# A change to a kernel

A Trainium2 kernel in raw Bass. Each change is traced through the code before it is run; then its result is given, and at the end why.

## The inputs

From the reference program:

~~~python
D_MODEL = 1024
BATCH = 1
SEQ = 128
DEPTH = 1
DEC_BATCH = 1
DEC_SEQ = 1024
PAST_LEN = 128
GRID_W = 64
ML_HEADS = 4
ML_DK = 128
ML_DV = 128
ML_WIDTH = ML_HEADS * ML_DV
HG_HEADS = 4
HG_DK = 128
HG_DV = 128
HG_WIDTH = HG_HEADS * HG_DV
AT_HEADS = 8
AT_KV_HEADS = 2
AT_GROUP = AT_HEADS // AT_KV_HEADS
AT_HD = 64
AT_WIDTH = AT_HEADS * AT_HD
N_BRANCH = 3
BRANCH_W = ML_WIDTH
FFN_HIDDEN = -(-8 * D_MODEL // (3 * 256)) * 256
CHUNK = 64
Q_BLOCK = 128
ROPE_THETA = 10000.0
EPS = 1e-6
IN_SIZES = (ML_HEADS * ML_DK, ML_HEADS * ML_DK, ML_WIDTH, ML_WIDTH, 2 * 2 * ML_HEADS,
            HG_HEADS * HG_DK, 2 * HG_HEADS * HG_DK, HG_WIDTH, HG_WIDTH,
            AT_HEADS * AT_HD, AT_KV_HEADS * AT_HD, AT_KV_HEADS * AT_HD, N_BRANCH * D_MODEL)
IN_COLS = 2 * ML_HEADS * ML_DK + 2 * ML_WIDTH + 4 * ML_HEADS + 3 * HG_HEADS * HG_DK + 2 * HG_WIDTH + (AT_HEADS + 2 * AT_KV_HEADS) * AT_HD + N_BRANCH * D_MODEL
~~~

The reference program's inputs, by name, type and shape:

~~~text
x_prompt: float32 [1, 128, 1024]
x_sample: float32 [1, 1024, 1024]
c: float32 [1, 1024]
cache_k: float32 [1, 1, 128, 2, 64]
cache_v: float32 [1, 1, 128, 2, 64]
state_ml_C: float32 [1, 1, 2, 4, 128, 128]
state_ml_n: float32 [1, 1, 2, 4, 128]
state_ml_m: float32 [1, 1, 2, 4]
state_hg_S: float32 [1, 1, 2, 4, 128, 128]
c_ctx: float32 [1024]
w_ada: float32 [1, 1024, 6144]
b_ada: float32 [1, 6144]
norm1_g: float32 [1, 1024]
norm2_g: float32 [1, 1024]
w_in: float32 [1, 1024, 8464]
ml_gate_b: float32 [1, 2, 2, 4]
ml_norm_g: float32 [1, 512]
hg_lb_logits: float32 [1, 2, 512]
hg_norm_g: float32 [1, 512]
q_norm_g: float32 [1, 64]
k_norm_g: float32 [1, 64]
w_branch: float32 [1, 3, 512, 1024]
w_out: float32 [1, 1024, 1024]
w_ffn_in: float32 [1, 1024, 5632]
w_ffn_out: float32 [1, 2816, 1024]
final_g: float32 [1024]
~~~

## The kernel

This version passes the check below. Parts that the changes do not touch are left out, as marked.

~~~python
from contextlib import ExitStack
import concourse.bass as bass
import numpy as np
from concourse import mybir
F32 = mybir.dt.float32
F32R = mybir.dt.float32r
I32 = mybir.dt.int32
BF16 = mybir.dt.bfloat16
ALU = mybir.AluOpType
ACT = mybir.ActivationFunctionType
AX = mybir.AxisListType
P = 128
# ... lines 13 to 16 left out
NT = T // P
# ... lines 18 to 22 left out
AH, KV, HD = 8, 2, 64
# ... lines 24 to 50 left out
class Phase:
# ... lines 52 to 59 left out
    def sb(self, name, shape, dt=F32):
        return self.stack.enter_context(self.nc.sbuf_tensor(f"{self.tag}_{name}", shape, dt))
    def sem(self, name):
        handle = self.nc.alloc_semaphore(f"{self.tag}_{name}")
# ... lines 64 to 69 left out
        self.eng, self.sem, self.n = eng, sem, 0
# ... lines 71 to 101 left out
def front(nc, g):
    io, ps = g.io, g.ps
# ... lines 104 to 108 left out
    with Phase(nc, "prj") as ph:
        both = ph.sb("fst", [P, 2 * T])
# ... lines 111 to 127 left out
        grow = g.grow
# ... lines 129 to 213 left out
        def _(sp):
            def load(u, src, width):
# ... lines 216 to 223 left out
            def weights(b):
                for s, u in enumerate(UW[b]):
                    load(u, w_source(b, s), 4 * blk_width(b))
# ... lines 227 to 247 left out
            for b in range(1, TB):
# ... lines 249 to 255 left out
                for a in BLOCKS.get(b, ()):
                    for s, u in enumerate(UA[a]):
                        load(u, io["w_ada"][4 + a][:, 4 * s:4 * s + 4, :].rearrange("p k n -> p (k n)"), UNIT)
# ... lines 259 to 279 left out
            for q in range(4):
                sp.dma_start(g.gate_rows[:, 512 * q:512 * q + 512], grow[32 * q:32 * q + 2, :]).then_inc(grow_out, 16)
# ... lines 282 to 284 left out
            for f in range(NFQ):
                if f + 2 < NFQ:
                    weights(TB + f + 2)
                if f == LF:
                    sp.wait_ge(x_mm, at_mm(f, 1, 1))
                    fill.load(sp, 2)
# ... lines 291 to 301 left out
            fill.load(sp, 2)
# ... lines 303 to 306 left out
        def _(gp):
            gp.memset(g.ident[:], 0.0).then_inc(pool, 1)
            gp.memset(half[:], -0.5).then_inc(pool, 1)
            gp.wait_ge(pool, 1)
            gp.affine_select(out=g.ident[:], in_=g.ident[:], compare_op=ALU.not_equal, fill=1.0,
# ... lines 312 to 325 left out
        def _(pe):
            def turn(n):
# ... lines 328 to 338 left out
                    bank = n % 4
                    if n >= 4:
                        pe.wait_ge(turn_ev, n - 3)
                for i in range(nt):
                    mm = pe.transpose(ps[:, bank, i * P:(i + 1) * P], xt[:, t0 + i, k * P:(k + 1) * P], g.ident[:])
                mm.then_inc(turned, 1)
            def gate_step(n, k, tiles):
                pe.wait_ge(h_split, nth(n, k))
                for i in tiles:
                    mm = three_passes(pe, ps[:, BANK0[i], 0:WK], [x[:, k, i * P:i * P + P] for x in g.h],
                                      [x[0][:, k * WK:k * WK + WK] for x in w], k == 0, k == KD - 1)
                    if k == KD - 1:
                        mm.then_inc(t_mm, 1)
            def ada_product(n):
                pe.wait_ge(ada_in[n], 16)
                if n >= 2:
                    pe.wait_ge(row_done, n - 1)
                ada_rows(pe, g, ROWS[n % 2], ada[n]).then_inc(row_mm, 1)
            def ada_columns(n):
                pe.wait_ge(row_done, n + 1)
                ada_turn(pe, g, COLS, ADA[n], tst[n % 2]).then_inc(col_mm, 1)
            def tile(b, i):
                if i == 0:
                    pe.wait_ge(lo_done, w_count(UW[b][-1]))
                n = NT * (b - 1) + i
                bank = n % 6
                pe.wait_ge(t_ev, NT - 2 + min(n, 2) + max(n - 5, 0))
                width = blk_width(b)
                for k in range(KD):
                    mm = three_passes(pe, ps[:, bank, 0:width], [x[:, k, i * P:i * P + P] for x in g.h],
                                      [x[b % 2][:, k * width:k * width + width] for x in w], k == 0, k == KD - 1)
                mm.then_inc(t_mm, 1)
                if i == NT - 1:
                    pe.sem_inc(blk_done, 1)
            def gate_turn(j):
                if j == 0:
                    pe.wait_ge(mg_done, 2 * NT)
                    pe.wait_ge(t_ev, NT)
                if j >= 2:
                    pe.wait_ge(g_taken, j - 1)
                for t in range(3):
                    mm = pe.transpose(ps[0:GR, 6 + j % 2, t * P:t * P + P], mg[:, 3 * (j // 2) + t, j % 2, :], g.ident[:])
                mm.then_inc(g_mm, 1)
            def product(a, s):
                u = UA[a][s]
                pe.wait_ge(raw_in[u % NR], 16 * (u // NR + 1))
                if s == 0:
                    if a == 0:
                        pe.wait_ge(g_taken, 6)
                    else:
                        pe.wait_ge(arow_done, a)
                for k in range(4):
                    r = slice(32 * k, 32 * k + 32)
                    mm = pe.matmul(ps[r, 7, :], g.sc[:, 4 * s + k, :], raw[u % NR][:, 512 * k:512 * k + 512], start=s == 0, stop=s == 1)
                mm.then_inc(ada_used, 1)
            def gather(a):
                pe.wait_ge(arow_done, a + 1)
                if a < 4:
                    ada_turn(pe, g, COLS, a, arow).then_inc(turn_mm, 1)
                else:
                    pe.wait_ge(col_done, 1)
                    q = 32 * (a - 4)
                    pe.matmul(ps[q:q + 2, 6, :], g.sel[:], arow, start=True, stop=True).then_inc(sum_mm, 1)
            pe.wait_ge(ident_done, 1)
            pe.wait_ge(rows_in, 80)
# ... lines 404 to 412 stand in the diff
            for n in range(4, 8):
                turn(n)
            keep_awake(6)
            ada_product(0)
            for n in range(8, 12):
                turn(n)
            ada_product(1)
            ada_columns(0)
            for n in range(12, 16):
                turn(n)
            ada_columns(1)
            keep_awake(16)
            pe.wait_ge(turn_ev, 2 * KD)
            pe.wait_ge(lo_done, w_count(UW[0][-1]))
            for k in range(KH):
                gate_step(0, k, (0,))
            ada_product(2)
            for k in range(KH):
                gate_step(1, k, (1, 2, 3, 4))
            ada_columns(2)
            ada_product(3)
# ... lines 434 to 439 stand in the diff
                gate_step(1, k, (1, 2, 3, 4))
                turn(14 + k)
            pe.wait_ge(mod_done, 2)
            pe.wait_ge(t_ev, 1)
            for k in range(KD):
                gate_step(2, k, (5, 6))
                if k < 2:
                    turn(22 + k)
            for i in (7, 8):
                pe.wait_ge(t_ev, i - 5)
                for k in range(KD):
                    gate_step(2, k, (i,))
            pe.sem_inc(blk_done, 1)
            for i in range(NT):
                tile(1, i)
                if i in (1, 3, 5):
                    gate_turn(i - 1)
                    gate_turn(i)
            for i in range(NT):
                tile(2, i)
            for b in range(3, TB):
                for i in range(NT):
                    tile(b, i)
                    for h, a in enumerate(BLOCKS.get(b, ())):
                        if i == 2 * h:
                            product(a, 0)
                            product(a, 1)
                        if i == 2 * h + 1:
                            gather(a)
            READY = {2: x_kept, 5: x_u2, 6: c22}
            FREED = {0: c11, 1: x_u1, 3: c21, 4: c12}
            SPLIT = {"t2": 1, "t3": 2, "t4": 3, "t1": 4}
            for f in range(NFQ):
                for n, name in enumerate(ORDER):
                    pe.wait_ge(x_lo, 7 * f + n + 1)
                    if f == 0 and name in SPLIT:
                        pe.wait_ge(t_lo, SPLIT[name])
                    if f == 0 and n == 0:
                        pe.wait_ge(t_ev, NT * TB)
                    if f == 0 and n == 3:
                        pe.wait_ge(sum_done, 4)
                    for q, (lo_, hi_) in enumerate(Q):
                        if n in READY:
                            pe.wait_ge(READY[n], 2 * f + q + 1)
                        elif f:
                            pe.wait_ge(FREED[n], 2 * f + q - 1)
                        for k in range(KH):
                            mm = three_passes(pe, ps[:, BANK[n][q], 0:hi_ - lo_], [x[:, k * P:k * P + P] for x in weight_of(f, n)],
                                              [x[:, lo_:hi_] for x in token_rows(name, k)],
                                              k == 0 and n not in CONTINUES, k == KH - 1, n in CONTINUES)
                        mm.then_inc(x_mm, 1)
            pe.wait_ge(c21, 2 * NFQ)
            pe.wait_ge(sum_done, 4)
            fill.multiply(pe, 1)
            pe.wait_ge(c12, 2 * NFQ)
            pe.wait_ge(kept_in, 32)
            fill.multiply(pe, 1)
        @block.scalar
        def _(act):
            def square(i):
                if i:
                    act.wait_ge(squared, i)
                act.activation(junk, xt[:, i, :], ACT.Square, accum_out=ss[:, i:i + 1]).then_inc(squared, 1)
            def keep_turn(n):
# ... lines 504 to 655 left out
        def _(v):
# ... lines 657 to 682 left out
            def rows_out(a):
# ... lines 684 to 686 left out
                v.tensor_tensor(grow[q:q + 2, :], ps[q:q + 2, 6, :], brow[q:q + 2, :], ALU.add).then_inc(sum_done, 1)
# ... lines 688 to 728 left out
            v.tensor_reduce(g.sel[:], g.ident[:].rearrange("p (j c) -> p c j", c=32)[:, 0:2, :], AX.X, ALU.add).then_inc(sel_done, 1)
# ... lines 730 to 913 left out
class Fill:
    def __init__(self, nc, hs, g, rows):
        sb = lambda name, shape, dt=F32: hs.enter_context(nc.sbuf_tensor(f"fill_{name}", shape, dt))
        with nc.sbuf_tensor("fill_rows", [98, 512], F32) as g.grow:
# ... lines 918 to 937 left out
        self.at = {"PE": 0, "ACT": 0, "DVE": 0, "SP": 0}
# ... lines 939 to 941 left out
        self.at[who] = min(lo + n, most)
# ... lines 943 to 945 left out
    def load(self, sp, n):
# ... lines 947 to 978 left out
    def multiply(self, pe, n):
        for _ in range(n):
# ... lines 981 to 1006 left out
def mlstm(nc, g):
    io, ps = g.io, g.ps
# ... lines 1009 to 1011 left out
    with Phase(nc, "mls") as ph:
# ... lines 1013 to 1032 left out
        sem = {n: ph.sem(n) for n in ("const", "r6", "wsl", "mol", "mask", "misc", "cols", "dx", "wsx", "qw", "smm", "pw",
                                      "kt", "kw", "cmm", "st", "omm", "dve", "y", "sq", "ss", "ms", "rstd", "yn", "ytm",
                                      "yte", "yout", "cout")}
# ... lines 1036 to 1041 left out
        def _(sp):
            gate = lambda h, lo, hi: g.gate_dram[h, lo:hi, :].rearrange("r t -> (r t)")
            def early(h):
# ... lines 1045 to 1049 left out
                for dst, src in ((ub[s][:].rearrange("p d t -> p (d t)"), gate(h, 0, 2).partition_broadcast(P)),
                                 (q[s][:], feat(R_MQ)), (k[s][:], feat(R_MK)), (va[s][:, :, 0:DK], tok(C_MV)),
                                 (decb[s][:], g.decay_dram[h].rearrange("d n -> (d n)").partition_broadcast(P)),
# ... lines 1053 to 1060 left out
            def late(h):
                if h:
                    sp.wait_ge(sem["omm"], 6 * h)
                sp.dma_start(wsb[:].rearrange("p d t -> p (d t)"), gate(h, 2, 4).partition_broadcast(P)).then_inc(sem["wsl"], 16)
# ... lines 1065 to 1069 left out
            with nc.allow_non_contiguous_dma(reason="one norm weight for a partition"):
# ... lines 1071 to 1073 left out
                for h in range(HEADS):
# ... lines 1075 to 1077 left out
                    fill.load(sp, 3)
# ... lines 1079 to 1081 left out
        def _(gp):
# ... lines 1083 to 1103 left out
        def _(pe):
            def scores(h, n):
# ... lines 1106 to 1114 left out
                for j in range(3):
                    c = slice(n * TH + j * P, n * TH + j * P + P)
                    mm = pe.transpose(ps[:, TR, j * P:(j + 1) * P], k[s][:, c], g.ident[:])
                mm.then_inc(sem["kt"], 1)
            def begin(h):
# ... lines 1120 to 1122 left out
                for j in range(NT):
                    mm = pe.transpose(ps[:, CT, 6 * j:6 * j + 6], r6[:, j * P:(j + 1) * P], g.ident[0:6, 0:6])
# ... lines 1125 to 1142 left out
            def work(h):
# ... lines 1144 to 1176 left out
                for t in range(NT):
                    mm = pe.transpose(ps[:, CA + t // 3, t % 3 * P:t % 3 * P + P], y[:, t, :], g.ident[:])
# ... lines 1179 to 1185 left out
        def _(act):
# ... lines 1187 to 1245 left out
        def _(v):
# ... lines 1247 to 1325 left out
def hgrn(nc, g):
    io, ps = g.io, g.ps
    LEVELS = 8
    OUT = (4, 5, 6)
    with Phase(nc, "hgr") as ph:
# ... lines 1331 to 1347 left out
        sem = {n: ph.sem(n) for n in ("const", "mask", "hfl", "gates", "ini", "lmm", "pc", "upd", "far", "diag", "ktm", "kte",
                                      "smm", "dve", "ynext", "ynext_hi", "ynext_lo", "omm", "sq", "ss", "ms", "rstd", "yn", "ytm", "yte", "yout", "cout", "st")}
# ... lines 1350 to 1362 left out
        def _(sp):
            def load(h):
# ... lines 1365 to 1380 left out
            with nc.allow_non_contiguous_dma(reason="one norm weight for a partition"):
                sp.wait_ge(g.mls_y, 16 * HEADS)
                load_f(0)
                load(0)
                fill.load(sp, 2)
                sp.dma_start(mask[:], io["hg_mask"]).then_inc(sem["mask"], 16)
                load_f(1)
                load(1)
                sp.dma_start(g.first_y[1][:].bitcast(F32), g.y_dram[0:4 * P, 0:TH].rearrange("(k p) n -> p k n", p=P)
                             ).then_inc(sem["ynext"], 16)
                for h in range(HEADS):
                    fill.load(sp, 3)
# ... lines 1393 to 1395 left out
                    if h + 2 < HEADS:
                        load_f(h + 2)
                        load(h + 2)
# ... lines 1399 to 1404 left out
        def _(gp):
# ... lines 1406 to 1421 left out
        def _(pe):
# ... lines 1423 to 1446 left out
            def work(h):
# ... lines 1448 to 1480 left out
                def turn(m):
# ... lines 1482 to 1488 left out
                    for j in range(3):
                        c = slice((first + j) * P, (first + j) * P + P)
                        mm = pe.transpose(ps[:, m % 2, j * P:j * P + P], kp[:, d, c], g.ident[:])
# ... lines 1492 to 1530 left out
                for t in range(NT):
                    mm = pe.transpose(ps[:, OUT[t // 3], t % 3 * P:t % 3 * P + P], hg[s][:, t, :], g.ident[:])
# ... lines 1533 to 1543 left out
        def _(act):
# ... lines 1545 to 1607 left out
        def _(v):
# ... lines 1609 to 1708 left out
def attention(nc, g):
    io, ps = g.io, g.ps
    NK = NT + 1
    H1 = HD + 1
    H2 = 2 * HD + 1
    G = AH // KV
    QS = HD ** -0.5
    TRIO, SLOTS = 3, 4
    LASTG = (LAT // P) * NT // TRIO - 1
    LAST = LAT // P - 1
    fill = g.fill
    with Phase(nc, "att") as ph:
        ph.sems += fill.sems + [g.last_y] + g.rest_y
        kt = [ph.sb(f"kt{n}", [P, KV, NK * P], F32R) for n in ("hi", "lo")]
        ptc = ph.sb("ptc", [P, AH * P])
        y = ph.sb("y", [P, AH, HD])
        kn = ph.sb("kn", [P, NT, KV, HD])
        with ExitStack() as later:
            over = lambda name, shape, dt=F32: later.enter_context(nc.sbuf_tensor(f"att_{name}", shape, dt))
            pt = [over(f"pt{i}", [P, KV, G * P]) for i in range(4)]
            trio = [over(f"trio{i}", [P, KV, G * P]) for i in range(2)]
        k2 = ph.sb("k2", [P, NT, KV, HD])
        kr = ph.sb("kr", [P, NK, KV, HD])
        kpart = [ph.sb("kparthi", [P, NK, KV, 2 * HD], F32R), ph.sb("kpartlo", [P, NK, KV, H1], F32R)]
        va = ph.sb("va", [P, NK, KV, H1])
        unit, zero = ph.sb("unit", [P, NK, KV]), ph.sb("zero", [P, G, 1])
        kss, kms, krs, khalf = (ph.sb(n, [P, NT * KV]) for n in ("kss", "kms", "krs", "khalf"))
        grow = ph.sb("grow", [P, 2, HD])
        tab = ph.sb("tab", [P, NT - 1, 2, HD // 2])
        qtab = ph.sb("qtab", [P, NT - 1, 4, HD // 2])
        r1, r2 = ph.sb("r1", [P, NT - 1, KV, HD // 2]), ph.sb("r2", [P, NT - 1, KV, HD // 2])
        q = ph.sb("q", [P, AH, HD])
        q2, qn, qr = (ph.sb(n, [P, AH, HD]) for n in ("q2", "qn", "qr"))
        u1, u2 = ph.sb("u1", [P, AH, HD // 2]), ph.sb("u2", [P, AH, HD // 2])
        qss, qms, qrs = (ph.sb(n, [P, AH]) for n in ("qss", "qms", "qrs"))
        qpart = [ph.sb(f"qpart{i}", [P, G, H2], F32R) for i in range(KV)]
        qt, qm = ([[ph.sb(f"{n}{s}{i}", [P, G * P], F32R) for i in range(KV)] for s in range(2)] for n in ("qt", "qm"))
        prc = g.hole
        ones, spread = ph.sb("ones", [P, 32]), ph.sb("spread", [P, G, HD])
        rs = ph.sb("rs", [P, KV, P])
        mxc, rsc = ph.sb("mxc", [P, AH]), ph.sb("rsc", [P, AH])
        yt = [ph.sb(f"yt{i}", [P, G, P]) for i in range(2)]
        STAGES = 6
        with ExitStack() as later:
            trio += [later.enter_context(nc.sbuf_tensor(f"att_trio{i}", [P, KV, G * P], F32)) for i in range(2, SLOTS)]
        b0st = [ph.sb(f"b0st{i}", [P, TH]) for i in range(STAGES)]
        names = ("load qload const knd kpow kout ktm kte qd qpow rope cpart qtm qte csmm cmx cex cptm cpte comm cdone "
                 "part s1 mx ptm pte s2 ex duo pv paired sums rc spread norm evict yout0 yout1 kv dve mly mlw mlhi b0w b0yh b0wh b0yl b0wl b0mm b0ev b0out0 b0out1 b0out2 b0out3 b0out4 b0out5 b1lo")
        sem = {n: ph.sem(n) for n in names.split()}
        g.att_y = [sem["yout0"], sem["yout1"]]
        for x in g.att_y:
            ph.sems.remove(x)
        block = ph.block()
        PT, ST, OB = 3, 4, 7
        def held(n):
            b, r = divmod(n, TRIO)
            return trio[b % SLOTS] if r == TRIO - 1 else pt[b % 2 * 2 + r]
        SHIFTS = range(0, 3)
        def turn(i, k):
            if i == 0:
                return (0, 1, 3, 5)[k]
            return 4 * i + (0, 2, 3, 5 if i < LAST else 4)[k]
        branch_unit = lambda u: (4 * (u // 12) + u % 4, u % 12 // 4)
        @block.sync
        def _(sp):
            tok = lambda c, w: g.tok_dram[:, c:c + w].rearrange("(t p) v -> p t v", p=P)
            def branch_w():
                sp.wait_ge(fill.lo, fill.tiles)
                sp.dma_start(g.wraw[:, 0:2048], io["w_branch"][0]).then_inc(sem["b0w"], 16)
            with nc.allow_non_contiguous_dma(reason="rows of 64 values"):
                sp.wait_ge(g.last_y, 16 * HEADS)
                fill.landed(sp)
                sp.dma_start(kn[:].rearrange("p t h d -> p t (h d)"), tok(C_AK, KV * HD)).then_inc(sem["load"], 16)
                sp.dma_start(kr[:, 8].rearrange("p h d -> p (h d)"), io["cache_k"]).then_inc(sem["load"], 16)
                sp.dma_start(grow[:].rearrange("p a d -> p (a d)"), io["qk_g"].partition_broadcast(P)).then_inc(sem["load"], 16)
                sp.dma_start(tab[:], io["rope"]).then_inc(sem["load"], 16)
                branch_w()
                sp.dma_start(q[:].rearrange("p h d -> p (h d)"), g.tok_dram[0:P, C_AQ:C_AQ + AH * HD]).then_inc(sem["qload"], 16)
                for kv in range(KV):
                    src = g.tok_dram[:, C_AV + kv * HD:C_AV + kv * HD + HD]
                    sp.dma_start(va[:, 0:8, kv, 0:HD], src[CTX:T, :].rearrange("(t p) v -> p t v", p=P)).then_inc(sem["kv"], 16)
                    sp.dma_start(va[:, 9, kv, 0:HD], src[0:CTX, :]).then_inc(sem["kv"], 16)
                    sp.dma_start(va[:, 8, kv, 0:HD], io["cache_v"][:, kv * HD:kv * HD + HD]).then_inc(sem["kv"], 16)
            sp.wait_ge(sem["qd"], 4)
            sp.dma_start(q[:].rearrange("p h d -> p (h d)"), g.tok_dram[P:2 * P, C_AQ:C_AQ + AH * HD]).then_inc(sem["qload"], 16)
            sp.wait_ge(sem["kpow"], 3)
            sp.dma_start(g.outs["k"], kn[:, 0].rearrange("p h d -> p (h d)")).then_inc(sem["kout"], 16)
            sp.dma_start(g.outs["v"], g.tok_dram[0:CTX, C_AV:C_AV + KV * HD]).then_inc(sem["kout"], 16)
            def queries_in(n):
                sp.wait_ge(sem["qd"], 4 * n)
                sp.dma_start(q[:].rearrange("p h d -> p (h d)"),
                             g.tok_dram[n * P:n * P + P, C_AQ:C_AQ + AH * HD]).then_inc(sem["qload"], 16)
            def rows_out(s):
                sp.dma_start(g.y_dram[2 * 4 * P:, s * P:s * P + P].rearrange("(t p) n -> p t n", p=P), yt[s % 2][:]).then_inc(sem[f"yout{s % 2}"], 16)
            queries_in(2)
            queries_in(3)
            sp.wait_ge(sem["pte"], 3)
            rows_out(0)
            queries_in(4)
            for i in range(LAST + 1):
                if i + 5 < NT:
                    queries_in(i + 5)
                sp.wait_ge(sem["norm"], i + 1)
                rows_out(i + 1)
                if i == 3:
                    sp.wait_ge(sem["b0mm"], 24)
                    for k in range(4):
                        sp.dma_start(g.ys0[:, 4 + k, :].bitcast(F32), g.y_dram[(4 + k) * P:(5 + k) * P, :]).then_inc(sem["mly"], 16)
                    for b in range(2):
                        sp.dma_start(g.wraw[:, 2048 * b:2048 * b + 2048], io["w_branch"][1 + b]).then_inc(sem["mlw"], 16)
            sp.wait_ge(sem["kout"], 32)
        @block.gpsimd
        def _(gp):
            gp.memset(khalf[:], -0.5).then_inc(sem["const"], 1)
            gp.memset(va[:, :, :, HD:H1], 1.0).then_inc(sem["const"], 1)
            gp.memset(ones[:], 1.0).then_inc(sem["const"], 1)
            gp.wait_ge(sem["const"], 1)
            gp.wait_ge(sem["knd"], 3)
            gp.tensor_tensor(krs[:], kms[:], khalf[:], ALU.pow).then_inc(sem["kpow"], 1)
            def inverse_norm(n):
                gp.wait_ge(sem["qd"], 4 * n + 3)
                gp.tensor_tensor(qrs[:], qms[:], khalf[:, 0:AH], ALU.pow).then_inc(sem["qpow"], 1)
            def rope(n, e):
                gp.wait_ge(sem["qd"], 4 * n + 4 + 4)
                x = qn[:].rearrange("p h (d e) -> p h d e", e=2)
                o = qr[:].rearrange("p h (d e) -> p h d e", e=2)
                w = lambda c: qtab[:, n, c, :].unsqueeze(1).broadcast_to([P, AH, HD // 2])
                a, b = (0, 1) if e == 0 else (2, 3)
                gp.tensor_tensor(u1[:], x[:, :, :, 0], w(a), ALU.mult).then_inc(sem["rope"], 1)
                gp.tensor_tensor(u2[:], x[:, :, :, 1], w(b), ALU.mult).then_inc(sem["rope"], 1)
                gp.wait_ge(sem["rope"], 6 * n + 3 * e + 2)
                gp.tensor_tensor(o[:, :, :, e], u1[:], u2[:], ALU.subtract if e == 0 else ALU.add).then_inc(sem["rope"], 1)
                gp.wait_ge(sem["rope"], 6 * n + 3 * e + 3)
            def add_trio(n, split=None):
                a, b, c = (held(TRIO * n + x) for x in range(TRIO))
                gp.wait_ge(sem["duo"], n + 1)
                gp.tensor_tensor(b[:], b[:], a[:], ALU.add).then_inc(sem["paired"], 1)
                gp.wait_ge(sem["paired"], 2 * n + 1)
                gp.wait_ge(sem["pv"], n + 1)
                if split is not None and split[0] <= LAST:
                    gp.wait_ge(sem["part"], 2 * split[0] + split[1] + 1)
                gp.tensor_tensor(c[:], c[:], b[:], ALU.add).then_inc(sem["paired"], 1)
            inverse_norm(0)
            for n in range(2):
                inverse_norm(n + 1)
                for e in range(2):
                    rope(n, e)
            inverse_norm(3)
            for i in range(LAST + 1):
                if i:
                    add_trio(3 * i - 1, (i + 1, 1))
                if i + 2 <= LAST:
                    rope(i + 2, 0)
                add_trio(3 * i)
                if i + 2 <= LAST:
                    rope(i + 2, 1)
# ... lines 1865 to 1867 left out
        def turn_queries(pe, kv, bank):
            for a in range(G):
                mm = pe.transpose(ps[:, bank, a * P:a * P + P], qpart[kv][:, a, 1:H2].bitcast(F32), g.ident[:])
            return mm
        def turn_shifts(pe, kv, bank):
            for a in range(G):
                mm = pe.transpose(ps[0:H1, bank, a * P:a * P + P], qpart[kv][:, a, 0:H1].bitcast(F32), g.ident[:])
            return mm
        @block.tensor
        def _(pe):
# ... lines 1878 to 1906 left out
            for part in range(2):
                rows = (P, H1)[part]
                for kv in range(KV):
                    for t0, nt in ((0, 4), (4, 4), (8, 2)):
                        if n >= 6:
                            pe.wait_ge(sem["kte"], n - 5)
                        for t in range(nt):
                            mm = pe.transpose(ps[0:rows, n % 6, t * P:t * P + P],
                                              kpart[part][:, t0 + t, kv, :].bitcast(F32), g.ident[:])
# ... lines 1916 to 1930 left out
            def context_turns():
                pe.wait_ge(sem["cex"], 8)
                for c in range(AH):
                    mm = pe.transpose(ps[:, 4 + c // G, c % G * P:c % G * P + P], prc[:, c * P:c * P + P], g.ident[:])
# ... lines 1935 to 1943 left out
            def context_output():
                pe.wait_ge(sem["cdone"], 1)
                pe.wait_ge(sem["pte"], 2)
                for t in range(4):
                    mm = pe.transpose(ps[:, PT, t * P:t * P + P], y[:, 2 * t:2 * t + 2, :].rearrange("p h d -> p (h d)"), g.ident[:])
# ... lines 1949 to 2101 left out
        def _(act):
# ... lines 2103 to 2155 left out
                    if b >= SLOTS and r == 2:
                        act.wait_ge(sem["sums"], (b - SLOTS) // TRIO + 1)
                    if b == 2 and r == 2:
                        for s in range(STAGES):
                            act.wait_ge(sem[f"b0out{s}"], 16 * 24 // STAGES)
                u = 2 * n + kv
                act.wait_ge(sem["s2"], u + 1)
                act.activation(held(n)[:, kv, :], ps[:, ST + u % 3, :], ACT.Exp, scale=QS).then_inc(sem["ex"], 1)
            def output(i):
                act.wait_ge(sem["pv"], 3 * i + 3)
                if i:
                    act.wait_ge(sem[f"yout{(i + 1) % 2}"], 16 * ((i - 1) // 2 + 1))
                act.activation(yt[(i + 1) % 2][:].rearrange("p t n -> p (t n)"), ps[:, OB, :], ACT.Copy).then_inc(sem["evict"], 1)
            def tile(i):
                more = i < LAST
                shifts(i, 1)
                for m in range(2 * NT):
                    if more and m == 4:
                        queries(i + 1, 1)
                    if more and m == 11:
                        shifts(i + 1, 0)
                    exponentials(i, m // KV, m % KV)
                    if i >= LAST - 1 and m in (6, 13, 17):
                        ahead(3 * (i - LAST + 1) + (6, 13, 17).index(m))
                if i + 2 <= LAST:
                    queries(i + 2, 0)
                output(i)
            def ahead(n):
                if n == 0:
                    act.wait_ge(sem["mly"], 64)
                if n == 4:
                    act.wait_ge(sem["mlw"], 32)
                if n < 4:
                    act.activation(g.ys0[:, n, :], g.ys0[:, 4 + n, :].bitcast(F32), ACT.Copy).then_inc(sem["mlhi"], 1)
                else:
                    b = n - 4
                    act.activation(g.wt[:, b, :], g.wraw[:, 2048 * b:2048 * b + 2048], ACT.Copy).then_inc(sem["mlhi"], 1)
            queries(0, 0)
            store(range(18, 19))
            queries(0, 1)
            act.wait_ge(sem["cptm"], 1)
            act.activation(ptc[:].rearrange("p (a n) -> p a n", a=2), ps[:, 4:6, :], ACT.Copy).then_inc(sem["cpte"], 1)
            store(range(19, 20))
            act.wait_ge(sem["ptm"], 3)
            act.activation(yt[0][:].rearrange("p t n -> p (t n)"), ps[:, PT, :], ACT.Copy).then_inc(sem["pte"], 1)
            store(range(20, 21))
            shifts(0, 0)
            store(range(21, 23))
            queries(1, 0)
            store(range(23, 24))
            put(23)
            for i in range(LAST + 1):
                tile(i)
        @block.vector
        def _(v):
            link = Chain(v, sem["dve"])
            wide = lambda x, n: x.unsqueeze(2).broadcast_to([P, n, HD])
            flat = lambda x: x.rearrange("p t h d -> p (t h) d")
            def weight_lo():
                v.wait_ge(sem["b0wh"], 1)
                v.tensor_tensor(g.wt[:, 3, :], g.wraw[:, 0:2048], g.wt[:, 1, :].bitcast(F32), ALU.subtract).then_inc(sem["b0wl"], 1)
            def branch_lo(c):
                v.wait_ge(sem["b0yh"], c)
                at = slice(c * TH, c * TH + TH)
# ... lines 2220 to 2225 stand in the diff
            v.tensor_reduce(kss[:], flat(k2[:]), AX.X, ALU.add).then_inc(sem["knd"], 1)
            v.wait_ge(sem["knd"], 2)
            v.tensor_scalar(kms[:], kss[:], 1.0 / HD, EPS, ALU.mult, ALU.add).then_inc(sem["knd"], 1)
            gq = grow[:, 0, :].rearrange("p (d e) -> p d e", e=2)
# ... lines 2230 to 2236 stand in the diff
            v.sem_inc(sem["kpow"], 2)
            x = kn[:, 1:].rearrange("p t h (d e) -> p t h d e", e=2)
            o = kr[:, 0:8].rearrange("p t h (d e) -> p t h d e", e=2)
            w = lambda c: tab[:, :, c, :].unsqueeze(2).broadcast_to([P, NT - 1, KV, HD // 2])
            for e in range(2):
                link(v.tensor_tensor(r1[:], x[:, :, :, :, 0], w(e), ALU.mult))
                link(v.tensor_tensor(r2[:], x[:, :, :, :, 1], w(1 - e), ALU.mult))
                link(v.tensor_tensor(o[:, :, :, :, e], r1[:], r2[:], ALU.subtract if e == 0 else ALU.add))
            link(v.tensor_copy(kr[:, 9], kn[:, 0]))
            weight_lo()
            for a in range(2):
                link(v.tensor_copy(flat(kpart[0][:, :, :, a * HD:a * HD + HD]), flat(kr[:])))
            link(v.memset(zero[:], 0.0))
            link(v.memset(unit[:], 1.0))
            v.tensor_copy(kpart[1][:, :, :, 0], unit[:]).then_inc(sem["knd"], 1)
            for kv in range(KV):
                v.tensor_tensor(kpart[1][:, :, kv, 1:H1], kr[:, :, kv, :], kpart[0][:, :, kv, 0:HD].bitcast(F32),
                                ALU.subtract).then_inc(sem["knd"], 1)
            def norm_a(n):
                v.wait_ge(sem["qload"], 16 * n + 16)
                v.tensor_tensor(q2[:], q[:], q[:], ALU.mult).then_inc(sem["qd"], 1)
                v.wait_ge(sem["qd"], 4 * n + 1)
                v.tensor_reduce(qss[:], q2[:], AX.X, ALU.add).then_inc(sem["qd"], 1)
                v.wait_ge(sem["qd"], 4 * n + 2)
                v.tensor_scalar(qms[:], qss[:], 1.0 / HD, EPS, ALU.mult, ALU.add).then_inc(sem["qd"], 1)
            def norm_b(n):
                v.wait_ge(sem["qpow"], n + 1)
                v.tensor_tensor(qn[:], q[:], wide(qrs[:], AH), ALU.mult).then_inc(sem["qd"], 1)
            def split(kv, done):
                x = qr[:].rearrange("p (a k) d -> p k a d", k=KV)[:, kv]
                link(v.tensor_copy(qpart[kv][:, :, 1:H1], x))
                v.tensor_tensor(qpart[kv][:, :, H1:H2], x, qpart[kv][:, :, 1:H1].bitcast(F32), ALU.subtract).then_inc(done, 1)
            norm_a(0)
            norm_b(0)
            v.wait_ge(sem["qd"], 4)
            v.tensor_copy(spread[:], g.ident[:, 0:P:32].unsqueeze(2).broadcast_to([P, G, HD])).then_inc(sem["dve"], 1)
            link.n += 1
            for kv in range(KV):
                link(v.tensor_copy(qpart[kv][:, :, 0:1], zero[:]))
            link(v.tensor_tensor(qr[:], qn[:], grow[:, 0, :].unsqueeze(1).broadcast_to([P, AH, HD]), ALU.mult))
            split(0, sem["cpart"])
            split(1, sem["cpart"])
            norm_a(1)
            norm_b(1)
            v.wait_ge(sem["csmm"], 1)
            link(v.tensor_reduce(mxc[:].rearrange("p (k a) -> p k a", k=KV), ps[:, 4:6, :].rearrange("p k (a n) -> p k a n", a=G),
                                 AX.X, ALU.max))
            v.tensor_scalar(mxc[:], mxc[:], -QS, None, ALU.mult).then_inc(sem["cmx"], 1)
            v.wait_ge(sem["rope"], 6)
            split(0, sem["part"])
            split(1, sem["part"])
            norm_a(2)
            def context_rows():
                v.wait_ge(sem["comm"], 1)
                r4 = rsc[:].rearrange("p (k a) -> p k a", k=KV)
                yk = y[:].rearrange("p (a k) d -> p k a d", k=KV)
                for kv in range(KV):
                    x = ps[:, 4 + kv, 0:G * H1].rearrange("p (a n) -> p a n", a=G)
                    link(v.reciprocal(r4[:, kv], x[:, :, HD]))
                    ins = v.tensor_tensor(yk[:, kv], x[:, :, 0:HD], r4[:, kv].unsqueeze(2).broadcast_to([P, G, HD]), ALU.mult)
                    ins.then_inc(sem["cdone"], 1) if kv else link(ins)
            def shift(i, h):
                kv, a = h // G, h % G
                v.wait_ge(sem["s1"], AH * i + h + 1)
# ... lines 2301 to 2320 left out
            def next_split(i, kv):
                v.wait_ge(sem["rope"], 6 * i + 6)
# ... lines 2323 to 2355 left out
def branch_tile(pe, ps, t, ws, y, banks=None, thirds=range(3)):
# ... lines 2357 to 2365 left out
def tail(nc, g):
    io, ps = g.io, g.ps
# ... lines 2368 to 2370 left out
    with Phase(nc, "tail") as ph:
# ... lines 2372 to 2476 left out
        scaled, h_full, b_hi, b_lo, t_sum = (ph.sem(n) for n in ("scaled", "h_full", "b_hi", "b_lo", "t_sum"))
# ... lines 2478 to 2512 left out
        def _(sp):
# ... lines 2514 to 2554 left out
            for a in range(2):
                sp.dma_start(g1[:, a, :], g.gate_rows[a, 0:D].partition_broadcast(P)).then_inc(g_in, 16)
# ... lines 2557 to 2630 left out
            for u in range(4, NU):
# ... lines 2632 to 2636 left out
                if u == 7:
                    sp.dma_start(g2p, g.gate_rows[0, D:2 * D].partition_broadcast(P)).then_inc(c_in, 16)
                    sp.dma_start(g2, g.gate_rows[1, D:2 * D].partition_broadcast(P)).then_inc(c_in, 16)
                    sp.dma_start(fg, io["final_g"].partition_broadcast(P)).then_inc(c_in, 16)
# ... lines 2641 to 2662 left out
        def _(gp):
# ... lines 2664 to 2701 left out
        def _(act):
# ... lines 2703 to 2905 left out
        def _(v):
            link = Chain(v, dve)
            def branch_lo(n, k):
                x = ys[n]
                v.wait_ge(y_hi, k + 1)
                v.tensor_tensor(x[:, KB + k, :], x[:, KB + k, :].bitcast(F32), x[:, k, :].bitcast(F32), ALU.subtract).then_inc(y_lo, 1)
# ... lines 2912 to 2928 left out
            for n in (1, 2):
                for t in range(8):
# ... lines 2931 to 2960 left out
                    if n < 2:
                        if 2 <= t < 6:
                            branch_lo(n + 1, t - 2)
# ... lines 2964 to 2987 left out
            def modulated(i):
# ... lines 2989 to 2995 left out
                v.tensor_tensor(x, ps[:, 4 + 2 * (i % 2):6 + 2 * (i % 2), :].rearrange("p a (k n) -> p (a k) n", n=P),
                                by(2, slice(0, KD)), ALU.mult).then_inc(scaled, 1)
                v.wait_ge(scaled, i + 1)
# ... lines 2999 to 3266 left out
        def _(pe):
# ... lines 3268 to 3275 left out
                if m == 0:
                    pe.sem_inc(mm_done, 1)
                    continue
                if m == 2:
                    branch_tile(pe, ps, t, [x[s] for x in w], ys[n], APART, range(2))
                    pe.wait_ge(taken, place[1, 0] + 1)
                    branch_tile(pe, ps, t, [x[s] for x in w], ys[n], APART, range(2, 3)).then_inc(mm_done, 1)
                    continue
                if m > 2:
                    pe.wait_ge(taken, place[1 + (m - 2) // 8, (m - 2) % 8] + 1)
                branch_tile(pe, ps, t, [x[s] for x in w], ys[n]).then_inc(mm_done, 1)
            def turn(i):
                pe.wait_ge(xs_done, i + 1)
                if i >= 2:
                    pe.wait_ge(scaled, i - 1)
                for k in range(KD):
                    ins = pe.transpose(ps[:, 4 + 2 * (i % 2) + k // 4, k % 4 * P:k % 4 * P + P], xs[i % 2][:, k * P:k * P + P],
                                       g.ident[:])
                ins.then_inc(turned, 1)
            def out(i, k):
                for n in range(2):
                    ins = three_passes(pe, ps[:, 2 * (i % 2) + n, :], [x[:, k, i * P:i * P + P] for x in h] if k else
                                       [first_tile(i), h[1][:, 0, i * P:i * P + P]],
                                       [x[:, 512 * n:512 * n + 512] for x in wo[k]], k == 0, k == KD - 1)
                if k == KD - 1:
                    ins.then_inc(o_mm, 1)
                if i == NT - 1 and k in (3, 5):
                    ins.then_inc(wo_used, 1)
            pe.wait_ge(taken, place[2, 6] + 1)
            for k in range(KD):
                pe.wait_ge(m_lo, k + 1)
                pe.wait_ge(wo_lo, k + 1)
                out(0, k)
                if k == 0:
                    pe.wait_ge(taken, 8 * NB)
                out(1, k)
            for i in range(2, NT):
                pe.wait_ge(gated, i - 1)
                for k in range(KD):
                    out(i, k)
                    if (i, k) in TURNS:
                        turn(TURNS[i, k])
            def product(n, q):
                v0, v1 = Q[q]
                name = ORDER[n]
                ws = [x.rearrange("p (k n) -> p k n", k=KH) for x in weight_hi_lo[n]]
                for k in range(KH):
                    ins = three_passes(pe, ps[:, BANK[n][q], 0:width(q)], [x[:, k, :] for x in ws],
                                       [x[:, k, v0:v1, :] for x in (high[name], low[name])],
                                       k == 0 and n not in CONTINUES, k == KH - 1, n in CONTINUES)
                ins.then_inc(mm, 1)
            FREED = {0: gate_done, 1: u1_done, 3: x_done, 4: c_done}
            READY = {2: kept, 5: u2_done, 6: v_done}
            for q in range(2):
                for n in range(7):
                    pe.wait_ge(f_lo, FIRST_LO[n])
                    if n == 0:
                        pe.wait_ge(b_lo, Q[q][1])
                        pe.wait_ge(gated, NT - 1 + q)
                    else:
                        pe.wait_ge(t_lo, 6 * q + LATER.index(ORDER[n]) + 1)
                    if n in (3, 4):
                        pe.wait_ge(scaled, NT - 1 + q)
                    if n in READY:
                        pe.wait_ge(READY[n], q + 1)
# ... lines 3341 to 3346 stand in the diff
                    for q in range(2):
                        if n in READY:
                            pe.wait_ge(READY[n], 2 * j + q + 1)
                        else:
                            pe.wait_ge(FREED[n], 2 * j + q - 1)
                        product(n, q)
            with pe.Fori(0, 10) as i:
                for s in range(2):
                    step(2 * i + 1 + s)
            step(L)
            def rows(u, r, start=False, stop=False, onto=False, bank=None, cols=0):
                e, lo = u % 3, 128 + 128 * r
                return three_passes(pe, ps[:, PRODUCTS[u // NP][1][r] if bank is None else bank, :],
                                    [x[:, lo:lo + P] for x in a_w[e]], [x[:, cols:cols + BL] for x in o_w[e]],
                                    start, stop, onto)
            def context(u):
                for c in range(2):
                    ins = rows(u, -1, u == 0, u == 2 * NP - 1, False, 6 + c, BL * c)
                return ins
            FREE_X = {1: (p1_kept, 1), 2: None, 3: (took, 3), 4: (took, 7), 5: (took, 11), 6: (took, 15)}
            def unit(u):
                n, p = divmod(u, NP)
                onto = PRODUCTS[n][2]
                pe.wait_ge(k_lo, 2 * u + 2)
                if u == 0:
                    pe.wait_ge(gate_done, 2 * NH)
                    pe.wait_ge(u1_done, 2 * NH)
                if n == 1:
                    ins = context(u)
                    if p == NP - 1:
                        ins.then_inc(ctx_mm, 1)
                for r in range(4):
                    if p == 0 and FREE_X.get(n):
                        sem, at = FREE_X[n]
                        pe.wait_ge(sem, at + r)
                    if u == 2 * NP and r >= 2:
                        pe.wait_ge(took, r - 1)
                    ins = rows(u, r, p == 0 and not onto, p == NP - 1, onto)
                    if u == NP - 1:
                        ins.then_inc(p1_mm, 1)
                if n == 0:
                    if u == 0:
                        pe.wait_ge(x_done, 2 * NH)
                        pe.wait_ge(c_done, 2 * NH - 1)
                    ins = context(u)
                ins.then_inc(k_mm, 1)
            for u in range(NU - 3):
                unit(u)
            for r in range(4):
                for u in range(NU - 3, NU):
                    if r == 0:
                        pe.wait_ge(k_lo, 2 * u + 2)
                    ins = rows(u, r, False, u == NU - 1, True)
                ins.then_inc(last_mm, 1)
OUTS = [("y_prompt", [CTX, D]), ("y_sample", [LAT, D]), ("k", [CTX, KV * HD]), ("v", [CTX, KV * HD]),
        ("ml_s", [2, HEADS * P, DK + 1]), ("ml_m", [HEADS, 2]), ("hg_s", [2, HEADS * P, DK])]
def build(nc, io, outs):
    with ExitStack() as stack:
        g = Core()
        g.io, g.outs = io, outs
        dram = lambda name, shape: nc.dram_tensor(name, shape, F32).ap()
        g.gate_rows = dram("gate_rows", [2, 2 * D])
        g.tok_dram = dram("tok_dram", [T, TW])
        g.feat_dram = dram("feat_dram", [10 * HALF, T])
        g.bg_dram = dram("bg_dram", [NBG * HALF, T])
# ... lines 3412 to 3419 left out
        g.ps = stack.enter_context(nc.psum_tensor("ps", [P, 8, 512], F32))
        g.ident = sb("ident", [P, P])
# ... lines 3422 to 3426 left out
        def operand(hs, name):
            return [hs.enter_context(nc.sbuf_tensor(f"{name}_{n}", [P, KD, T], F32R)) for n in ("hi", "lo")]
# ... lines 3429 to 3463 left out
def lay_out(i):
    w_in = np.asarray(i["w_in"])[0]
    o = {}
    at = {}
# ... lines 3468 to 3470 left out
        at[name] = w_in[:, pos:pos + n]
# ... lines 3472 to 3503 left out
    o["qk_g"] = np.concatenate([np.asarray(i["q_norm_g"])[0], np.asarray(i["k_norm_g"])[0]])
# ... lines 3505 to 3508 left out
    o["rope"] = np.stack([np.cos(ang), np.sin(ang)], axis=1).astype(np.float32).reshape(LAT // P, P, 2, HD // 2) \
# ... lines 3510 to 3528 left out
def kernel(**inputs):
# ... lines 3530 to 3533 left out
    io = {name[3:]: nc.dram_tensor(name, a.shape, mybir.dt.from_np(a.dtype), kind="ExternalInput").ap()
          for name, a in arrays.items()}
# ... lines 3536 to 3538 left out
    y_prompt, y_sample, k, v, ml_s, ml_m, hg_s = (np.asarray(r[f"out_{name}"]) for name, _ in OUTS)
# ... lines 3540 to 3544 left out
~~~

## The check

Each version is built for the chip and then run in the instruction-level simulator with its race detector on. The run must end, and the outputs must be finite and agree with the reference within bounds. A version can fail by a data race, a semaphore race, a deadlock, NaN or inf, wrong values, a read of memory that it has not written, or a refusal by the build. The simulator fills memory that was never written with NaN and refuses most reads of bytes that still belong to an earlier tile.

## Change 1, to the kernel above

~~~diff
--- before.py
+++ after.py
@@ -404,9 +404,9 @@
             pe.transpose(VCOL, rows[:], g.ident[0:80, 0:80]).then_inc(vcol_mm, 1)
             pe.wait_ge(sc_done, 1)
             pe.wait_ge(sel_done, 1)
-            def keep_awake(n):
+            def keep_awake(n, at=ps[:, 7, 0:P]):
                 for _ in range(n):
-                    pe.matmul(ps[:, 7, 0:P], g.ident[:], g.ident[:], start=True, stop=True)
+                    pe.matmul(at, g.ident[:], g.ident[:], start=True, stop=True)
             for n in range(4):
                 turn(n)
             keep_awake(16)
@@ -434,6 +434,7 @@
             turn(16)
             ada_columns(3)
             turn(17)
+            keep_awake(12, ps[:, 6, 256:256 + P])
             for k in range(KH, KD):
                 gate_step(0, k, (0,))
             for k in range(KH, KD):
@@ -2220,6 +2221,7 @@
                 v.tensor_tensor(g.ys0[:, 4:8, at], g.ys0[:, 4:8, at].bitcast(F32), g.ys0[:, 0:4, at].bitcast(F32),
                                 ALU.subtract).then_inc(sem["b0yl"], 1)
             branch_lo(1)
+            branch_lo(2)
             v.wait_ge(sem["load"], 64)
             v.tensor_tensor(k2[:], kn[:], kn[:], ALU.mult).then_inc(sem["knd"], 1)
             v.wait_ge(sem["knd"], 1)
@@ -2230,7 +2232,6 @@
             for c, (e, t) in enumerate(((0, 0), (1, 1), (0, 1), (1, 0))):
                 link(v.tensor_tensor(qtab[:, :, c, :], tab[:, :, t, :],
                                      gq[:, :, e].unsqueeze(1).broadcast_to([P, NT - 1, HD // 2]), ALU.mult))
-            branch_lo(2)
             v.wait_ge(sem["kpow"], 1)
             link(v.tensor_tensor(flat(kn[:]), flat(kn[:]), wide(krs[:], NT * KV), ALU.mult))
             link(v.tensor_tensor(flat(kn[:]), flat(kn[:]), grow[:, 1, :].unsqueeze(1).broadcast_to([P, NT * KV, HD]), ALU.mult))
@@ -3341,6 +3342,10 @@
                     product(n, q)
                     if q == 0 and n == 3:
                         turn(NT - 1)
+                    if q == 0 and n == 6:
+                        pe.wait_ge(scaled, NT)
+                        for _ in range(16):
+                            pe.matmul(ps[:, 4, 0:P], g.ident[:], g.ident[:], start=True, stop=True)
             def step(j):
                 for n in range(7):
                     pe.wait_ge(f_lo, 7 * j + n + 1)
~~~

### Trace

1. Hunks in order.
   - `keep_awake` gains `at`, whose default is the old target, bank 7 columns 0:128.
   - After `turn(17)`, `keep_awake(12, ps[:, 6, 256:256 + P])` writes bank 6, columns 256 to 383, on all partitions.
   - `branch_lo(2)` moves up on the vector queue, ahead of the `load` wait. It touches `g.ys0` columns 2*TH to 3*TH, `b0yh` and `b0yl`.
   - In the tail, after `product(6, 0)`, PE waits `scaled` at NT and writes bank 4 columns 0:128 sixteen times.

2. The default is evaluated once, at the `def`, and gives the old access pattern. The calls `keep_awake(16)` and `keep_awake(6)` are therefore unchanged.

3. Operands of the new matmuls: `g.ident` is F32 [128,128] in SBUF and is complete, since PE waited `ident_done`. Each output is 128 fp32 columns inside one bank, which is legal.

4. Who uses bank 6 around the second hunk? The assignment of `COLS` is left out, but printed lines bear on it. In `gather`, branch `a >= 4` waits `col_done` at 1 and then writes `ps[q:q + 2, 6, :]`; branch `a < 4` writes `COLS`. That wait makes sense if `COLS` lies in bank 6 and must be read out first. `gate_turn` takes banks 6 and 7, but only after `mg_done` and `t_ev` at NT.

5. PE's run there: `ada_product(3)`, `turn(16)`, `ada_columns(3)` (waits `row_done` at 4, writes `COLS`, increments `col_mm` to 4), `turn(17)`, the twelve new matmuls, then the remaining gate steps. Only after those comes `pe.wait_ge(mod_done, 2)`, before tiles 5 and 6 start. The name and place of that wait indicate the modulation columns being taken out of PSUM, freeing a bank.

6. Is the reader of `COLS` finished by the first new matmul? The reader can start once `col_mm` arrives. `row_done` at 4 precedes `ada_columns(3)` and so cannot cover a read of its result. `turn(17)` has hidden waits, but its printed purpose is a transpose into its own bank. No printed wait on `mod_done` or `col_done` stands between `col_mm` 4 and the first, middle or twelfth new matmul.

7. Do disjoint columns help? Columns 256:384 look picked to miss the values. The Trainium skill's PSUM page says a TensorE write and a VectorE or ScalarE read of one bank and quadrant at once collide, even at disjoint columns. The new output covers all four quadrants, so a reader of any partition is exposed.

8. Could `start=True` also spoil an open sum? It clears the written-bits of the whole of bank 6. Tiles 0 to 4 are open then. The waits `t_ev >= i - 5` for tiles 7 and 8, and tile n's wait of 7, 8, 9 for banks 0, 1, 2, fit banks 0, 1, 2 for tiles 0, 1, 2. `BANK0` is left out, but nothing printed puts an open group in bank 6, so this suspicion is the weaker one.

9. Moved `branch_lo(2)`: it waits `b0yh >= 2`, then subtracts on its own slice, disjoint from `branch_lo(1)`. `b0yl` still gets its increments in the same order. Does the producer of `b0yh` need a `knd` or `kpow` value that now comes later? The printed GpSimd stream never increments `b0yh`, and its `knd >= 3` is merely delayed; the scalar lines are left out. No cycle is visible.

10. Tail: could the wait `scaled >= 9` hang? `turn(8)` was issued after `product(3, 0)`, and the next pass, q = 1, n = 0, needs `b_lo` at `Q[1][1]`, which covers the last token tile and so needs `modulated(8)` anyway. The wait only comes sooner, and `product(6, 0)` has already raised `mm`.

11. Tail bank 4: `modulated(8)` reads banks 4 and 5, and `scaled >= 9` closes that read. Does a q = 0 result sit in bank 4? At n = 3 and 4 the printed waits are `scaled` 8 for q = 0 (after turn 7, banks 6 and 7) and 9 for q = 1. Banks 4 and 5 thus fall to q = 1, whose fresh groups begin with a start. The filler is overwritten there, in PE order.

12. Weighing: the tail filler is guarded by the `scaled` wait and the move by `b0yh`. The filler in bank 6 has no guard against the engine taking the columns out after `col_mm`, while the `mod_done` wait stands later. The likely first failure is an unordered PSUM bank conflict on bank 6. What stays open is that `COLS` and the reader's lines are unseen.

Verdict before the run: it fails with a data race (chance of passing: 30 in 100).

### Result

The version failed with a data race.

~~~text
PsumBankConflict: PSUM bank conflict (core 0): DVE READ(ps) and the earlier PE WRITE(ps) both use PSUM bank 6, partitions 0-31, and nothing orders them: the earlier instruction is PE instruction #203 and engine DVE is only synchronized with PE instructions through #191.
Prior Instruction I-508 :  PE Matmult out=[dt.float32@ps_set+3328:[[4096, 128], [1, 128]]] in=[dt.float32@ident_set:[[128, 128], [1, 128]], dt.float32@ident_set:[[128, 128], [1, 128]]] start_tensor_calc=True stop_tensor_calc=True tile_size=(128, 128) tile_position=(0, 0) 
Current Instruction I-4329 : DVE TensorTensor wait:S[prj_col_mm]>=4 out=[dt.float32@mcol_set+24:[[32, 128], [1, 8]]] in=[dt.float32@ps_set+3096:[[4096, 128], [1, 8]], dt.float32@vcol_set+12:[[80, 128], [1, 4], [0, 2]]] op=AluOpType.add  update:S[prj_dve]++1
~~~

## Trying a fix

Step 6 found it: offset 3328 is the filler's bank 6, column 256; DVE's read at 3096, behind `prj_col_mm` 4, is column 24; DVE is synchronized only through PE #191, not #203. The filler needs that read finished: likely `mod_done` at 2, the existing wait before tile 5.

~~~diff
--- before.py
+++ after.py
@@ -435,5 +435,4 @@
             ada_columns(3)
             turn(17)
-            keep_awake(12, ps[:, 6, 256:256 + P])
             for k in range(KH, KD):
                 gate_step(0, k, (0,))
@@ -442,4 +441,5 @@
                 turn(14 + k)
             pe.wait_ge(mod_done, 2)
+            keep_awake(12, ps[:, 6, 256:256 + P])
             pe.wait_ge(t_ev, 1)
             for k in range(KD):
~~~

All twelve matmuls now follow `mod_done` at 2, which likely comes after the last column read, and precede tiles 5 and 6, whose fresh groups start later in PE order. No wait or count is added, so no new deadlock arises here. The open points are the unseen producer of `mod_done`, and a second fault hidden behind the first: the moved `branch_lo(2)` or the tail filler. Both look guarded, so passing is likely. Chance of passing: 83 in 100.

The patched version passed the check.

The run confirms that the filler after `mod_done` at 2 no longer conflicts with the column read; the patch cures the fault with a wait that already stood there. That this wait covers the read was a guess at left-out lines, which the pass supports; a chip did not run it. The patch gives up the filler between `turn(17)` and the remaining gate steps. The moved `branch_lo(2)` and the tail filler passed together with it.

## Why change 1 failed

The deciding rule comes from the message and agrees with the Trainium skill's PSUM page: two engines must not use one bank and quadrant at once, disjoint columns included. Before the change, `keep_awake` wrote only bank 7, and between `ada_columns(3)` and `mod_done` at 2 no printed PE line names bank 6; the table `BANK0` behind `gate_step` and part of `turn` are left out.

A chip would be harmed when the two overlap: the page says hardware does not arbitrate, raises `PSUM_COLLISION` and mostly gives colliding readers wrong data. The chip was not run.

The trace in hindsight. Steps 6 and 7 decided it, and they hold. Step 4 placed `COLS` in bank 6 by inference from `gather`, since its definition is left out; the message's read confirms the bank. Step 5 read `mod_done` as the sign that the columns are taken out; the patched version, which puts the filler behind that wait, agrees with it. Step 6 also rested on the unseen part of `turn`; the message settles that nothing there orders the pair. Step 8's bank assignment and step 11's claim that banks 4 and 5 fall to q = 1 rest on left-out tables. The patched version keeps the moved `branch_lo(2)` and the tail filler, so in the simulator neither failed the check.

To carry over. When a filler matmul is put into another PSUM bank, list every other engine that reads or writes the same quadrants of that bank around it, and find the wait that puts each such access before or after the matmul; choosing unused columns of the same bank and quadrants does not help.
